# A change to a kernel

A Trainium2 kernel in raw Bass. Each change is traced through the code before it is run; then its result is given, and at the end why.

## The inputs

From the reference program:

~~~python
D_MODEL = 1024
BATCH = 1
SEQ = 256
DEPTH = 2
DEC_BATCH = 8
DEC_SEQ = 4
PAST_LEN = 1024
PAGE_SIZE = 128
SGU_GROUPS = 4
SGU_GROUP_DIM = D_MODEL // 8
SGU_DIM = SGU_GROUPS * SGU_GROUP_DIM
CHUNK = 128
MOBA_HEADS = 8
MOBA_HEAD_DIM = D_MODEL // 16
MOBA_DIM = MOBA_HEADS * MOBA_HEAD_DIM
MOBA_BLOCK = 256
MOBA_TOPK = 3
MOBA_Q_CHUNK = 32
MEM_LEN = 256
MEM_HEADS = 4
MEM_HEAD_DIM = D_MODEL // 8
MEM_DIM = MEM_HEADS * MEM_HEAD_DIM
D_FF = ((8 * D_MODEL // 3 + 255) // 256) * 256
ROPE_THETA = 10000.0
NORM_EPS = 1e-6
MASK_VALUE = -1e30
IN_SPLITS = [SGU_DIM, 2 * SGU_DIM, 2 * SGU_DIM + MOBA_DIM, 2 * SGU_DIM + 2 * MOBA_DIM, 2 * SGU_DIM + 3 * MOBA_DIM, 2 * SGU_DIM + 3 * MOBA_DIM + MEM_DIM]
IN_COLS = IN_SPLITS[-1] + 3 * D_MODEL
kernel_name = "hybrid_gmlp_moba_memory_decoder_step"
~~~

The reference program's inputs, by name, type and shape:

~~~text
x_prompt: float32 [1, 256, 1024]
x_sample: float32 [8, 4, 1024]
mem_prompt: float32 [1, 256, 1024]
cache_k: float32 [2, 80, 128, 8, 64]
cache_v: float32 [2, 80, 128, 8, 64]
cache_mem_k: float32 [2, 8, 256, 4, 128]
cache_mem_v: float32 [2, 8, 256, 4, 128]
page_table: int32 [8, 8]
ffn1_norm: float32 [2, 1024]
ffn1_w1: float32 [2, 1024, 2816]
ffn1_w3: float32 [2, 1024, 2816]
ffn1_w2: float32 [2, 2816, 1024]
mix_norm: float32 [2, 1024]
w_in: float32 [2, 1024, 6144]
sgu_ln_g: float32 [2, 512]
sgu_ln_b: float32 [2, 512]
sgu_w: float32 [2, 4, 128, 128]
sgu_b: float32 [2, 4, 128]
mem_norm: float32 [2, 1024]
w_mem_kv: float32 [2, 1024, 1024]
w_a_out: float32 [2, 512, 1024]
w_b_out: float32 [2, 512, 1024]
w_c_out: float32 [2, 512, 1024]
w_o: float32 [2, 1024, 1024]
ffn2_norm: float32 [2, 1024]
ffn2_w1: float32 [2, 1024, 2816]
ffn2_w3: float32 [2, 1024, 2816]
ffn2_w2: float32 [2, 2816, 1024]
final_norm: float32 [1024]
~~~

## The kernel

This version passes the check below. Parts that the changes do not touch are left out, as marked.

~~~python
from contextlib import ExitStack
import numpy as np
import concourse.bass as bass
from concourse import mybir
F32 = mybir.dt.float32
F32R = mybir.dt.float32r
I32 = mybir.dt.int32
ALU = mybir.AluOpType
ACT = mybir.ActivationFunctionType
AX = mybir.AxisListType
P = 128
D = 1024
KD = D // P
SEQ, DEC_B, DEC_T = 256, 8, 4
NS = DEC_B * DEC_T
T = SEQ + NS
DEPTH = 2
FF = 2816
KF = FF // P
W = 256
SGU = 512
GATE0 = 3072
MEM = 256
PAST = 1024
PAGE = 128
HD = 64
SC_MOBA = HD ** -0.5
SC_MEM = 128 ** -0.5
EPS = 1e-6
NEG = -1e30
UP = FF // W
C_ID = 0
C_COS, C_SIN = 128, 128 + T
C_CAUSAL = C_SIN + T
C_NEWMASK = C_CAUSAL + 384
C_TRIL = C_NEWMASK + 256
C_REP = C_TRIL + 128
C_BLOCKW = C_REP
C_OWN = C_BLOCKW + 4
C_ALL = C_OWN + 4
G_FFN1, G_MIX, G_FFN2, G_MEM, G_FINAL, G_LNG, G_LNB, G_ALL = 0, 16, 32, 48, 64, 72, 80, 88
def constants():
# ... lines 43 to 45 left out
    pos = np.concatenate([np.arange(SEQ), np.tile(PAST + np.arange(DEC_T), DEC_B)]).astype(np.float32)
# ... lines 47 to 64 left out
HEADS = 12
LAYER_UNITS = 224
U_MEM, U_QK, U_SLOT, U_GA, U_BRB, U_WO, U_FFN2 = 68, 76, 84, 100, 140, 148, 156
DOWN_NK = [8, 8, 6]
SLOT_TILES = [8, 9, 2, 3, 0, 1, 10, 11]
def gate_steps():
    def pair(b, g):
        return [(b, g, 0), (b, g, 1)]
    a3, c3 = [("a", 3, None)], [("c", 3, None)]
    return (pair("A", 0) + pair("A", 1) + [("a", 0, None)] + pair("A", 2) + [("a", 1, None)] + pair("A", 3) + [("a", 2, None)]
            + [("C", 0, 0)] + a3 + [("C", 0, 1)] + pair("C", 1) + [("c", 0, None)] + pair("C", 2) + [("c", 1, None)]
            + pair("C", 3) + [("c", 2, None)] + pair("B", 0) + pair("B", 1) + [("B", 2, 0)] + c3 + [("B", 2, 1)] + pair("B", 3))
STEPS = gate_steps()
N_STEPS = len(STEPS)
WO_ORDER = [(0, 0), (1, 0), (0, 1), (1, 1), (2, 0), (2, 1), (3, 0), (3, 1)]
def step_unit(n):
    return U_GA + sum(1 if k in "ABC" else 2 for k, _, _ in STEPS[:n])
def layer_units():
    def tile(name, t, k0=0, nk=KD):
        return [(name, t, k0 + h * nk // 2, nk // 2) for h in range(2)]
    def ffn(f):
        u = []
        for i in range(UP):
            u += tile(f"ffn{f}_w1", i) + tile(f"ffn{f}_w3", i)
        for t in range(12):
            u += tile(f"ffn{f}_w2", t // 3, 8 * (t % 3), DOWN_NK[t % 3])
        return u
    def gate(kind, g):
        return tile("w_in", g + (GATE0 + "ABC".index(kind) * D) // W)
# ... lines 94 to 111 left out
UNITS = layer_units()
N_UNITS = DEPTH * LAYER_UNITS
NR, NH = 6, 4
def kh_of(n):
    return UNITS[n % LAYER_UNITS][3]
RES = 48
RES_FFN, RES_MEM, RES_Q, RES_K, RES_TILES, RES_GATE = 13, 2, 1, 1, 4, 4
Q_K, Q_MK, Q_MV, Q_V, QUADS = 0, 16, 20, 24, 40
HOMES = (["X", "Y", "Q0", "Q1", "Q2", "Q3", "Y", "Q0", "Q1", "Q2", "Q3", "W", "Y", "Q0", "Q1", "Q2"]
         + ["Q3", "W", "Q0", "Q1"] * 2 + [("W", "Q0", "Q1", "Q2", "Y")[i % 5] for i in range(16)])
HELD = 8
HOME_NAMES = ("X", "Y", "Q0", "Q1", "Q2", "Q3", "W")
QUAD_STEP = {Q_MK + i: 4 for i in range(4)}
QUAD_STEP.update({Q_MV + i: 9 + 2 * (i // 2) for i in range(4)})
QUAD_STEP.update({Q_V + i: 13 + 2 * (i // 2) + i // 8 for i in range(16)})
def quad_unit(q):
    return U_SLOT + (q | 3) if q < Q_MK else step_unit(QUAD_STEP[q] + 1) - 1
FIRST_LOAD = {0: 46, 1: 52, 2: 74, 3: 77, 4: 79, 5: 81, 11: 96}
def load_after(q):
    if q in FIRST_LOAD:
        return FIRST_LOAD[q]
    prev = max(p for p in range(q) if HOMES[p] == HOMES[q])
    free = quad_unit(prev)
    if q == Q_V + 3:
        free = step_unit(13) - 1
    if q == Q_V + 4:
        free = step_unit(14) - 1
    return free + NR
def by_pool(q):
    return 8 <= q < Q_MK or q >= Q_V + 8
def quad_use(L, q):
    mine = [p for p in range(QUADS) if HOMES[p] == HOMES[q] and by_pool(p) == by_pool(q)]
    return HOMES[q], L * len(mine) + mine.index(q) + 1
def user_before(L, q):
    prev = [p for p in range(q) if HOMES[p] == HOMES[q]]
    if prev:
        return QUADS * L + prev[-1] + 1
    return (QUADS * (L - 1) + max(p for p in range(QUADS) if HOMES[p] == HOMES[q]) + 1) if L else 0
PAIR_OUT = {4: 0, 6: 2, 8: 4, 9: 6}
def turn_of(h):
    return h % 3 if h < 8 else h % 2
def bank_uses():
    def layer(L):
        u = [("rs1", 0)] if L == 0 else []
        u += [("kS0", 0), ("vr0", 2), ("vr1", 3), ("kS1", 1),
              ("vr2", 2), ("newS", 2), ("nT", 2), ("kS2", 0), ("ln1", 3), ("ln2", 3), ("pTa0", 2), ("pTb0", 3),
              ("pTn0", 1), ("kS3", 1), ("vn0", 2), ("vn1", 3), ("sgu0", 3)]
        for n in range(HEADS + 2):
            u += [("S0", 0), ("S1", 2), ("sgu1", 1), ("sgu2", 3), ("sgu3", 2)] if n == 0 else []
            u += [("ms", 3)] if n == 4 else []
            u += [("mpT", 3)] if n == 7 else []
            u += [("mo0", 3)] if n == 9 else []
            u += [("mo1", 3)] if n == 11 else []
            u += [(f"moT{n - 12}", 0)] if n in (12, 13) else []
            u += [("oG0", 3)] if n == 13 else []
            u += [(f"O{PAIR_OUT[n]}", 2)] if n in PAIR_OUT else [(f"O{n - 2}", 2)] if n >= 10 else []
            u += [(f"S{n + 1}", 0), (f"S{n + 2}", 2)] if n in (1, 3, 5) else [(f"S{n + 1}", 0)] if 8 <= n + 1 < HEADS else []
            u += [(f"PT{n - 1}", 1)] if 1 <= n <= HEADS else []
        u += [("pTa1", 0), ("pTb1", 1), ("pTn1", 2), ("oT0", 0), ("oG1", 3), ("oT1", 0)]
        return [(f"{n}.{L}", b) for n, b in u]
    return [x for L in range(DEPTH) for x in layer(L)] + [("rsf", 0)]
def number_banks():
    n, f, table, fills = [0] * 4, [0] * 4, {}, {}
    for name, b in bank_uses():
        n[b] += 1
        table[name] = (b, n[b])
        if name.split(".")[0] not in BY_QUADS:
            f[b] += 1
            fills[name] = f[b]
    return table, fills
POOL_SUMS = ("memsum.0", "rsm.0", "rs2.0", "rs1.1", "rsm.1", "rs2.1")
BY_QUADS = ("kS0", "kS1", "kS2", "kS3", "ms", "mo0", "mo1", "oG0", "oG1")
TILED = ("ffn1_w1", "ffn1_w3", "ffn1_w2", "ffn2_w1", "ffn2_w3", "ffn2_w2", "w_in", "w_mem_kv", "w_a_out", "w_b_out",
         "w_c_out", "w_o")
def tiled(w):
    depth, rows, cols = w.shape
    return np.ascontiguousarray(w.reshape(depth, rows // P, P, cols // W, W).transpose(0, 3, 2, 1, 4))
def build(nc, A):
    st = ExitStack()
    base = [16512]
    def at(name, shape, dt, offset):
        return nc.alloc_sbuf_tensor_at(name, shape, dt, offset=offset)
    def room(nbytes):
        o = base[0]
        base[0] += (nbytes + 31) // 32 * 32
        assert base[0] <= 229344, base[0]
        return o
    def sb(name, shape, dt=F32):
        return at(name, shape, dt, room(int(np.prod(shape[1:])) * 4))
    def sem(name):
        return st.enter_context(nc.semaphore(name))
# ... lines 203 to 216 left out
    hl = sb("h_lo", [P, KF, T], F32R)
    cst = sb("consts", [P, C_ALL])
    gains = sb("gains", [P, G_ALL])
    memn = sb("memn_T", [P, KD, MEM])
    u_at = base[0]
    u_t = sb("u_T", [P, 4, T])
    gv = sb("gv_T", [P, 4, T])
    qk_at = base[0]
    qk = sb("qk_T", [P, 8, T])
    cq_at = base[0]
    cq = sb("cq_T", [P, 4, T])
    rows_at = base[0]
    rows_a = sb("rows_a", [P, 3, 512])
    vrows_at = base[0]
    vrows = sb("v_rows", [P, 2, 512])
    vnew = sb("v_new_by_pair", [P, P])
    new_PT1 = sb("new_probs_T1", [P, P])
    mkT = sb("mk_T", [P, 4, MEM])
    mvrow = sb("mv_rows", [P, 2, 512])
    wmT = sb("sgu_wT", [P, 4, P])
    sgb = sb("sgu_bias", [P, 4, P])
    sil_at = base[0]
    sil = sb("sil", [P, 2, T])
    hf = sb("hf", [P, 2, T])
    scaled = sb("scaled", [P, 2, T])
    rstd_at = base[0]
    rstd = sb("rstd", [P, T])
    sqs = sb("square_sums", [P, T])
    totals = sb("column_totals", [P, T])
    w4 = sb("sgu_w_first", [P, DEC_T, 4, DEC_T])
    mixed = sb("sample_mixed", [P, 4, DEC_B, DEC_T])
    mixed_j = sb("sample_product", [P, 4, DEC_B, DEC_T])
    stat = sb("stat", [P, 96])
    ptab = sb("page_ids", [1, DEC_B * 8], I32)
    ones_t = sb("ones", [P, P])
    ones = ones_t[:]
    eps_t = sb("eps", [P, 1])
    soft2 = sb("soft2", [P, 2, 256])
    soft_at = base[0]
    soft = [sb(f"soft{i}", [P, 2, 256]) for i in range(2)] + [soft2]
    ptp = [sb(f"probs_T{i}", [P, 4, P]) for i in range(2)]
    ptp.append(at("probs_T2", [P, 4, P], F32, u_at + 4608))
    tail_hi, tail_lo = hh_at + 8 * T * 4, hl_at + 8 * T * 4
    S = at("scores", [P, 2, PAST + P], F32, tail_lo)
    PT = at("past_probs_T", [P, 9, P], F32, tail_lo + 9216)
    new_T = S[:, 1, 768:1024]
    new_PT = [PT[:, 8, :], new_PT1[:]]
    PB = 2048
# ... lines 265 to 270 left out
        "Q3": [hh_at + 4608, hh_at + 4608 + PB, hl_at + 4608, hl_at + 4608 + PB],
        "W": [work_at + PB * e for e in range(4)],
    }
    page = {b: [at(f"page_{b}_{e}", [P, 512], F32, o) for e, o in enumerate(page_at[b])] for b in HOME_NAMES}
    mem_h = at("mem_hi", [P, KD, MEM], F32R, u_at)
    mem_l = at("mem_lo", [P, KD, MEM], F32R, qk_at)
    memsq = at("mem_squares", [P, KD, MEM], F32, u_at)
    mrstd = at("mem_rstd", [P, MEM], F32, vrows_at + PB)
    qbd_both = at("q_blockdiag", [P, 2, 4, 4, 32], F32, sil_at)
    qbd = [qbd_both[:, g] for g in range(2)]
    acc = at("merged", [P, KD, T], F32, u_at)
    yout = at("y_out", [P, KD, T], F32, qk_at)
    gsil = [at(f"gate_sigmoid{i}", [P, 2, T], F32, rows_at + 2304 * i) for i in range(2)]
    sig_b = [at("gate_b01", [P, 4, T], F32, cq_at), at("gate_b23", [P, 4, T], F32, sil_at)]
    lnsq = at("ln_square", [P, 4, T], F32, rows_at)
    mem_pt = at("mem_probs_T", [P, 4, P], F32, rstd_at)
    smem = at("mem_scores", [P, 2, 256], F32, tail_lo)
    ident = cst[:, C_ID:C_ID + P]
    epsc = eps_t[:]
    res = st.enter_context(nc.psum_tensor("res", [P, 4, 512], F32))
    gb = st.enter_context(nc.psum_tensor("gb", [P, 4, 512], F32))
    def rs(s, n=T):
        return res[:, 2 * s:2 * s + 2, 0:n]
    raw_loaded = [sem(f"raw_loaded{u}") for u in range(NR)]
    first_raw, first_hi, first_lo = sem("first_unit_raw"), sem("first_unit_hi"), sem("first_unit_lo")
    hi_done, lo_done, w_used = sem("hi_done"), sem("lo_done"), sem("w_used")
# ... lines 297 to 306 left out
    sgw_ready, ya_ready, y_hi, y_lo = sem("sgu_w_masked"), sem("ya_ready"), sem("y_hi"), sem("y_lo")
# ... lines 308 to 318 left out
    def loaded(q):
        return (pool_loaded if by_pool(q) else page_loaded)[HOMES[q]]
# ... lines 321 to 327 left out
    def bk(name):
        return gb[:, banks[name][0], :]
    def fill(name):
        return filled[banks[name][0]], fills[name]
    def own_heads(name):
        return bk(name)[:, 0:P].rearrange("p (b c x) -> p c b x", b=4, c=4)
    def own_scale(i):
        return stat[:, 72 + 4 * i:76 + 4 * i]
    pair_rows = [S[:, 0, 1024:1152], S[:, 0, 512:640], S[:, 0, 640:768], S[:, 1, 512:640]]
    pair_products = [S[:, 0, 512:1024], S[:, 0, 0:512], S[:, 0, 0:512], S[:, 1, 0:512]]
    def empty(name):
        return emptied[banks[name][0]], banks[name][1]
    def queries(n, qt):
        flat = soft[turn_of(n)][:].rearrange("p q k -> p (q k)")
        at_, end = ((0, 128), (128, 384))[qt] if n < 8 else ((0, 256), (256, 512))[qt]
        return flat[:, at_:end]
    def filled_of(name):
        return filled[banks[name][0]]
    def emptied_of(name):
        return emptied[banks[name][0]]
    wt = {n: A[n] for n in TILED}
# ... lines 349 to 352 left out
    def _(pe):
# ... lines 354 to 356 left out
        def claim(name):
            b, n = banks[name]
            claimed[b] += 1
            assert claimed[b] == n, name
            if n > 1:
                pe.wait_ge(emptied[b], n - 1)
        def drained(name):
            pe.wait_ge(*empty(name))
# ... lines 365 to 387 left out
        def tile(s, nk, moving, n=T, ready=None):
            for h in range(2):
                half(s, h, nk, moving, n, ready=ready)
# ... lines 391 to 406 left out
        def normed(k):
            return nh[:, k, :], nl[:, k, :]
        def sum_of(name, src, n, *ready):
            claim(name)
            pe.wait_ge(*ready)
            pe.matmul(bk(name)[:, 0:n], ones, src[:, 0, 0:n], start=True, stop=True).then_inc(filled_of(name), 1)
        def ffn(L, f):
            F = 2 * L + f - 1
# ... lines 415 to 420 left out
            for t in range(12):
                g, part = t // 3, t % 3
                nk, s = DOWN_NK[part], g % 2
                for h in range(2):
                    if g == 0:
                        pe.wait_ge(h_ready, UP * F + (8 * part + (h + 1) * nk // 2 - 1) // 2 + 1)
                    half(s, h, nk, lambda k: (hh[:, 8 * part + k, :], hl[:, 8 * part + k, :]),
                         begin=part == 0 and h == 0, end=part == 2 and h == 1)
        def transposes(name, src, dst_cols):
            claim(name)
            for d, i_ in zip(dst_cols, src):
                mm = pe.transpose(d, i_, ident[0:i_.shape[0], 0:i_.shape[0]])
            mm.then_inc(filled_of(name), 1)
        def turned_pairs(L, i, name):
            pe.wait_ge(compacted, 4 * L + i + 1)
            transposes(name, [pair_rows[i]], [bk(name)[:, 0:P]])
        def rows(name, src, t):
            c0, m = t * P, (P if t < 2 else NS)
            transposes(name, [src[:, c, c0:c0 + m] for c in range(4)], [bk(name)[0:m, c * P:(c + 1) * P] for c in range(4)])
        def key_quad(L, q, q_, name, col):
            b, use = quad_use(L, q)
            pe.wait_ge(loaded(q), 64 * use)
            for c in range(4):
                for e in range(4):
                    mm = pe.matmul(bk(name)[32 * e:32 * e + 32, col:col + P], q_[:, c, e, :],
                                   page[b][e][:, c * P:(c + 1) * P], start=c == 0, stop=c == 3)
            mm.then_inc(quad_used, 1)
        def value_quad(L, q, probs, name, begin, end):
            b, use = quad_use(L, q)
            pe.wait_ge(loaded(q), 64 * use)
            for e in range(4):
                mm = pe.matmul(bk(name)[32 * e:32 * e + 32, :], probs[:, 32 * e:32 * e + 32], page[b][e][:],
                               start=begin, stop=end)
            mm.then_inc(quad_used, 1)
        def mix(L):
            def mem_moving(k):
                return mem_h[:, k, :], mem_l[:, k, :]
            if L == 0:
                pe.wait_ge(ld_const, 16)
            def w_in_half(i):
                half((i // 2) % 2, i % 2, 8, normed)
            def keys(n):
                if n == 0:
                    pe.wait_ge(qbd_ready, 3 * L + 1)
                if n == 8:
                    pe.wait_ge(qbd_ready, 3 * L + 2)
                if n % 4 == 0:
                    claim(f"kS{n // 4}.{L}")
                key_quad(L, Q_K + n, qbd[n // 8], f"kS{n // 4}.{L}", (n % 4) * P)
# ... lines 470 to 488 left out
            for c in range(4):
                mm = pe.matmul(bk(f"vr2.{L}")[32 * c:32 * c + 32, 0:P], work[:, c, SEQ:T], ident, start=True, stop=True)
            mm.then_inc(filled_of(f"vr2.{L}"), 1)
            w_in_half(14)
            w_in_half(15)
# ... lines 494 to 498 left out
            for c in range(4):
                mm = pe.matmul(bk(f"newS.{L}")[32 * c:32 * c + 32, 0:256].rearrange("p (g m) -> p g m", g=2),
                               qk[:, 4 + c, SEQ:T], qbd_both[:, :, c].rearrange("p g e r -> p g (e r)"), start=True, stop=True)
            mm.then_inc(filled_of(f"newS.{L}"), 1)
            w_in_half(16)
            drained(f"newS.{L}")
# ... lines 505 to 514 left out
            pe.wait_ge(s_exp, 2 * L + 1)
            probs_T(L, 0, "a", 0)
            probs_T(L, 0, "b", 1)
            w_in_half(21)
            probs_T(L, 0, "n", 2)
            pe.wait_ge(vn_ready, L + 1)
            rows(f"vn0.{L}", gv, 0)
            rows(f"vn1.{L}", gv, 1)
            w_in_half(22)
            w_in_half(23)
            for i in range(12, 16):
                keys(i)
            def spatial(g):
                nm = f"sgu{g}.{L}"
                claim(nm)
                for t in range(2):
                    mm = pe.matmul(bk(nm)[:, t * P:(t + 1) * P], rows_a[:, t, g * P:(g + 1) * P], wmT[:, g, :],
                                   start=True, stop=True)
                mm.then_inc(filled_of(nm), 1)
            pe.wait_ge(sgw_ready, L + 1)
            for t in range(2):
                drained(f"vn{t}.{L}")
            spatial(0)
            gates(L, spatial)
        def probs_T(L, G, part, i):
            if part == "n":
                pe.wait_ge(new_scaled, 2 * L + G + 1)
                transposes(f"pTn{G}.{L}", [S[:, G, PAST:PAST + P]], [bk(f"pTn{G}.{L}")[:, 0:P]])
            else:
                nm = f"pT{part}{G}.{L}"
                transposes(nm, [S[:, G, (4 * i + j) * P:(4 * i + j + 1) * P] for j in range(4)],
                           [bk(nm)[:, j * P:(j + 1) * P] for j in range(4)])
        def branch(j):
            return lambda k: (hh[:, 4 * j + k, :], hl[:, 4 * j + k, :])
        def gates(L, spatial):
            def pair_scores(n):
                claim(f"S{n}.{L}")
                claim(f"S{n + 1}.{L}")
                for qt in range(2):
                    for i in range(2):
                        f = slice(HD * i, HD * i + HD)
                        mm = pe.matmul(bk(f"S{n + i}.{L}")[:, qt * P:(1 + 2 * qt) * P], qk[f, n // 2, qt * P:(qt + 1) * P],
                                       qk[f, 4 + n // 2, 0:(1 + qt) * P], start=True, stop=True)
                        if qt:
                            mm.then_inc(filled_of(f"S{n + i}.{L}"), 1)
            def mem_scores(n):
                nm = f"S{n}.{L}"
                claim(nm)
                for qt in range(2):
                    mm = pe.matmul(bk(nm)[:, qt * 256:(qt + 1) * 256], cq[:, n - 8, qt * P:(qt + 1) * P], mkT[:, n - 8, :],
                                   start=True, stop=True)
                mm.then_inc(filled_of(nm), 1)
            def head_turn(n):
                nm = f"PT{n}.{L}"
                pe.wait_ge(p_nrm, HEADS * L + n + 1)
                blocks = [0, 1, 2] if n < 8 else [0, 2, 1, 3]
                flat = soft[turn_of(n)][:].rearrange("p q k -> p (q k)")
                transposes(nm, [flat[:, b * P:(b + 1) * P] for b in blocks],
                           [bk(nm)[:, i * P:(i + 1) * P] for i in range(len(blocks))])
            def pair_out(n):
                nm = f"O{n}.{L}"
                drained(f"PT{n + 1}.{L}")
                claim(nm)
                for t in range(2):
                    for i in range(2):
                        mm = pe.matmul(bk(nm)[HD * i:HD * i + HD, t * P:SEQ], vrows[:, t, (n + i) * HD:(n + i + 1) * HD],
                                       ptp[turn_of(n + i)][:, 2 * t:2 + t, :], start=t == 0, stop=t == 1)
                mm.then_inc(filled_of(nm), 1)
            def mem_out(n):
                pt, nm, c = ptp[turn_of(n)], f"O{n}.{L}", n - 8
                drained(f"PT{n}.{L}")
                claim(nm)
                for t in range(2):
                    mm = pe.matmul(bk(nm)[:, 0:SEQ], mvrow[:, t, c * P:(c + 1) * P], pt[:, 2 * t:2 * t + 2, :],
                                   start=t == 0, stop=t == 1)
                mm.then_inc(filled_of(nm), 1)
            for t in range(3):
                drained(f"vr{t}.{L}")
            def values(n):
                G, j = n // 8, n % 8
                if j == 0:
                    claim(f"oG{G}.{L}")
                    for part in "ab":
                        drained(f"pT{part}{G}.{L}")
                value_quad(L, Q_V + n, PT[:, j, :], f"oG{G}.{L}", j == 0, j == 7)
            def turned_out(G):
                nm = f"oT{G}.{L}"
                claim(nm)
                drained(f"pTn{G}.{L}")
                pe.matmul(bk(nm)[:, 0:P], vnew[:], new_PT[G], start=True, stop=False)
                pe.wait_ge(compacted, 4 * L + 3 + G)
                pe.matmul(bk(nm)[:, 0:P], pair_rows[2 + G], ident, start=False, stop=True).then_inc(filled_of(nm), 1)
            for n in range(N_STEPS):
                kind, g, h = STEPS[n]
                assert unit[0] == LAYER_UNITS * L + step_unit(n)
                if n == 0:
                    pair_scores(0)
                if kind in "AC":
                    half(0, h, 8, normed)
                elif kind == "B":
                    half(g % 2, h, 8, normed)
                else:
                    pe.wait_ge(y_lo, 3 * L + (1 if kind == "a" else 2))
                    tile(1, 4, branch(0 if kind == "a" else 1))
                if n == 0:
                    for part in (1, 2, 3):
                        spatial(part)
                if n == 4:
                    pe.wait_ge(qbd_ready, 3 * L + 3)
                    claim(f"ms.{L}")
                    for i in range(4):
                        key_quad(L, Q_MK + i, qbd[i // 2], f"ms.{L}", i * P)
                if n == 7:
                    drained(f"ms.{L}")
                    transposes(f"mpT.{L}", [smem[:, i, t * P:(t + 1) * P] for i in range(2) for t in range(2)],
                               [bk(f"mpT.{L}")[:, i * P:(i + 1) * P] for i in range(4)])
                if n in (9, 11):
                    i = (n - 9) // 2
                    if n == 9:
# ... lines 634 to 668 left out
        for L in range(DEPTH):
# ... lines 670 to 676 left out
        for k in (6, 7):
            pe.wait_ge(sq_ready, 4 * 3 * DEPTH + k - 2)
            mm = pe.matmul(bk("rsf")[:, 0:T], ones, work[:, k, :], start=False, stop=k == 7)
        mm.then_inc(filled_of("rsf"), 1)
    @block.scalar
    def _(act):
        tiles = [0, 0]
        def done(i):
            act.wait_ge(w_used, i + 1)
        def wait(sem_value):
            act.wait_ge(*sem_value)
# ... lines 688 to 701 left out
        def taken(s):
            tiles[s] += 1
            act.wait_ge(evac[s], tiles[s])
        def take(i, s, dst, func, n=T):
            done(i)
            tiles[s] += 1
            act.activation(dst, rs(s, n), func).then_inc(evac[s], 1)
        def deviation(name):
            if name in POOL_SUMS:
                std, n = (mrstd, MEM) if name == "memsum.0" else (sqs, T)
                act.wait_ge(totals_ready, POOL_SUMS.index(name) + 1)
                act.activation(std[:], totals[:, 0:n], ACT.Sqrt, bias=epsc).then_inc(std_ready, 1)
            else:
                wait(fill(name))
                act.activation(sqs[:], bk(name)[:, 0:T], ACT.Sqrt, bias=epsc).then_inc(emptied_of(name), 1)
        def square(g):
            act.activation(work[:, 2 * g:2 * g + 2, :], x[:, 2 * g:2 * g + 2, :], ACT.Square, scale=D ** -0.5)\
                .then_inc(sq_ready, 1)
        def gained(k, gain):
            act.activation(nh[:, k, :], x[:, k, :], ACT.Copy, scale=gains[:, gain + k:gain + k + 1]).then_inc(nh_ready, 1)
        def new_x(g, s, stage, gain=None):
            act.wait_ge(x_ready, 4 * (stage - 1) + g + 1)
            if gain is not None:
                gained(2 * g, gain)
            taken(s)
            if gain is not None:
                gained(2 * g + 1, gain)
            square(g)
# ... lines 730 to 742 left out
        def final_gain(k):
            act.activation(yout[:, k, :], x[:, k, :], ACT.Copy, scale=gains[:, G_FINAL + k:G_FINAL + k + 1])\
                .then_inc(xg_ready, 1)
# ... lines 746 to 794 left out
            def normal(g):
                act.wait_ge(nf_ready, 4 * L + g + 1)
                act.activation(nh[:, 2 * g:2 * g + 2, :], work[:, 2 * g:2 * g + 2, :], ACT.Copy).then_inc(mixh_ready, 1)
            def mem_tile(t, dst):
                hi(m + 2 * t + 4)
                hi(m + 2 * t + 5)
                take(m + 2 * t + 1, t % 2, dst, ACT.Copy, MEM)
# ... lines 802 to 819 left out
            def slot(i):
                hi(v + i + 4)
            def rows_out(nm, buf, t):
                m_ = P if t < 2 else NS
                wait(fill(f"{nm}{t}.{L}"))
                act.activation(buf[0:m_, t, :], bk(f"{nm}{t}.{L}")[0:m_, :], ACT.Copy).then_inc(emptied_of(f"{nm}{t}.{L}"), 1)
# ... lines 826 to 867 left out
        def past_probs(L, G, part):
            nm = f"pT{part}{G}.{L}"
            wait(fill(nm))
            if part == "n":
                act.activation(new_PT[G], bk(nm)[:, 0:P], ACT.Copy).then_inc(emptied_of(nm), 1)
            else:
                i = "ab".index(part)
                act.activation(PT[:, 4 * i:4 * i + 4, :], bk(nm).rearrange("p (j m) -> p j m", j=4), ACT.Copy)\
                    .then_inc(emptied_of(nm), 1)
        def high(j, src):
            act.activation(hh[:, 4 * j:4 * j + 4, :], src, ACT.Copy).then_inc(y_hi, 1)
# ... lines 879 to 957 left out
        for L in range(DEPTH):
# ... lines 959 to 966 left out
    def _(dve):
        tiles = [0, 0]
        steps = [0]
        def done(i):
            dve.wait_ge(w_used, i + 1)
        def wait(sem_value):
            dve.wait_ge(*sem_value)
        def step(ins):
            ins.then_inc(dve_step, 1)
            steps[0] += 1
            dve.wait_ge(dve_step, steps[0])
        def col(a, n=1):
            return stat[:, a:a + n]
        def lo(n):
            if n >= N_UNITS:
                return
            kh = kh_of(n)
            if n == 0:
                dve.wait_ge(first_hi, 1)
                dve.tensor_tensor(wlo[0][:, 0:2, :], wraw[0][:, 0:2, :], whi[0][:, 0:2, :].bitcast(F32), ALU.subtract)\
                    .then_inc(first_lo, 1)
                dve.wait_ge(hi_done, 1)
                dve.tensor_tensor(wlo[0][:, 2:4, :], wraw[0][:, 2:4, :], whi[0][:, 2:4, :].bitcast(F32), ALU.subtract)\
                    .then_inc(lo_done, 1)
                return
            dve.wait_ge(hi_done, n + 1)
            dve.tensor_tensor(wlo[n % NR][:, 0:kh, :], wraw[n % NR][:, 0:kh, :], whi[n % NH][:, 0:kh, :].bitcast(F32),
                              ALU.subtract).then_inc(lo_done, 1)
        def taken(s):
            tiles[s] += 1
            dve.wait_ge(evac[s], tiles[s])
        def both(a):
            return a.unsqueeze(1).broadcast_to([P, 2, T])
        def low(k, F, gain):
            dve.wait_ge(nh_ready, 8 * F + k + 1)
            dve.scalar_tensor_tensor(nl[:, k, :], x[:, k, :], gains[:, gain + k:gain + k + 1], nh[:, k, :].bitcast(F32),
                                     ALU.mult, ALU.subtract).then_inc(norm_ready, 1)
        def add_to_x(i, g, s, factor):
            done(i)
            tiles[s] += 1
            for c, sem_ in ((0, x_ready), (1, evac[s])):
                xk = x[:, 2 * g + c, :]
                dve.scalar_tensor_tensor(xk, res[:, 2 * s + c, 0:T], factor, xk, ALU.mult, ALU.add).then_inc(sem_, 1)
        def add_squares(stage, g, last=3):
            dve.wait_ge(sq_ready, 4 * stage + g + 1)
            step(dve.tensor_tensor(work[:, 0:2, :], work[:, 0:2, :], work[:, 2 * g:2 * g + 2, :], ALU.add))
            if g == last:
                dve.tensor_tensor(work[:, 0, :], work[:, 0, :], work[:, 1, :], ALU.add).then_inc(sqs_ready, 1)
        def inverse_deviation(name):
            if name in POOL_SUMS:
                dve.wait_ge(std_ready, POOL_SUMS.index(name) + 1)
            else:
                wait(empty(name))
            to, std = (mrstd, mrstd) if name == "memsum.0" else (rstd, sqs)
            step(dve.reciprocal(to[:], std[:]))
        def ffn(L, f, u0, gain):
            F = 2 * L + f - 1
            def low_half(i):
                dve.wait_ge(hh_ready, UP * F + i + 1)
                dve.tensor_tensor(hl[:, 2 * i:2 * i + 2, :], hf[:], hh[:, 2 * i:2 * i + 2, :].bitcast(F32), ALU.subtract)\
                    .then_inc(h_ready, 1)
# ... lines 1028 to 1093 left out
        def mix(L):
# ... lines 1095 to 1101 left out
            def normal(g):
                for k in (2 * g, 2 * g + 1):
                    i = dve.scalar_tensor_tensor(work[:, k, :], x[:, k, :], gains[:, L * 8 + G_MIX + k:L * 8 + G_MIX + k + 1],
                                                 rstd[:], ALU.mult, ALU.mult)
                i.then_inc(nf_ready, 1)
            def normal_low(g):
                dve.wait_ge(mixh_ready, 4 * L + g + 1)
                dve.tensor_tensor(nl[:, 2 * g:2 * g + 2, :], work[:, 2 * g:2 * g + 2, :],
                                  nh[:, 2 * g:2 * g + 2, :].bitcast(F32), ALU.subtract).then_inc(mixn_ready, 1)
# ... lines 1111 to 1125 left out
            tril = cst[:, C_TRIL:C_TRIL + P].unsqueeze(1).broadcast_to([P, 4, P])
            dve.tensor_tensor(wmT[:], wmT[:], tril, ALU.mult).then_inc(sgw_ready, 1)
            tiles[0] += 2
            tiles[1] += 2
# ... lines 1130 to 1132 left out
            def rope_sin(o, shifted):
                dve.wait_ge(shifted, 128 * (L + 1))
                step(dve.tensor_tensor(qk[:, o:o + 4, :], qk[:, o:o + 4, :], sinb, ALU.mult))
            def rope_cos(o, done_):
                step(dve.tensor_tensor(work[:, o:o + 4, :], work[:, o:o + 4, :], cosb, ALU.mult))
                dve.tensor_tensor(qk[:, o:o + 4, :], qk[:, o:o + 4, :], work[:, o:o + 4, :], ALU.add).then_inc(done_, 1)
                dve.wait_ge(done_, L + 1)
            for i in range(4):
# ... lines 1141 to 1159 left out
            def slot(i):
                lo(v + i + 4)
            def key_scores(G, half):
                nm = f"kS{2 * G + half}.{L}"
                dve.wait_ge(quad_used, QUADS * L + Q_K + 8 * G + 4 * half + 4)
                blk = S[:, G, 512 * half:512 * half + 512]
                dve.tensor_scalar(blk, bk(nm), SC_MOBA, None, ALU.mult).then_inc(emptied_of(nm), 1)
                wait(empty(nm))
                step(dve.tensor_reduce(col(16 + 20 * G + 2 * half, 2), blk.rearrange("p (b k) -> p b k", b=2), AX.X, ALU.add))
            def select(G):
                b = 16 + 20 * G
                step(dve.tensor_reduce(col(b + 4), col(b, 4), AX.X, ALU.min))
                step(dve.tensor_scalar(col(b + 6, 4), col(b, 4), col(b + 4), None, ALU.is_equal))
                step(dve.tensor_tensor(col(b + 10, 4), col(b + 6, 4), cst[:, C_BLOCKW:C_BLOCKW + 4], ALU.mult))
                step(dve.tensor_reduce(col(b + 5), col(b + 10, 4), AX.X, ALU.max))
                step(dve.tensor_scalar(col(b + 14, 4), col(b + 10, 4), col(b + 5), NEG, ALU.is_equal, ALU.mult))
                for n in range(4):
                    i = dve.tensor_scalar(S[:, G, n * 256:(n + 1) * 256], S[:, G, n * 256:(n + 1) * 256], col(b + 14 + n), None,
                                          ALU.add)
                step(i)
                dve.tensor_reduce(col(b + 18), S[:, G, :], AX.X, ALU.max, negate=True).then_inc(s_max, 1)
            def new_probs(G):
                dve.wait_ge(s_exp, 2 * L + G + 1)
                step(dve.reciprocal(col(60 + G), col(16 + 20 * G + 19)))
                dve.tensor_scalar(own_scale(2 + G), cst[:, C_OWN:C_OWN + 4], col(60 + G), None, ALU.mult)
                dve.tensor_scalar(S[:, G, PAST:PAST + P], S[:, G, PAST:PAST + P], col(60 + G), None, ALU.mult)\
                    .then_inc(new_scaled, 1)
            def by_token(a, j0=0):
                return a.rearrange("p g (b t) -> p g b t", b=DEC_B)[:, :, :, j0:DEC_T]
            def sample_gating():
                v, u = by_token(gv[:, :, SEQ:T]), by_token(u_t[:, :, SEQ:T])
                for j in range(DEC_T):
                    n = DEC_T - j
                    to = mixed_j if j else mixed
                    step(dve.tensor_tensor(to[:, :, :, j:], v[:, :, :, j:j + 1].broadcast_to([P, 4, DEC_B, n]),
                                           w4[:, j, :, j:].unsqueeze(2).broadcast_to([P, 4, DEC_B, n]), ALU.mult))
                    if j:
                        step(dve.tensor_tensor(mixed[:, :, :, j:], mixed[:, :, :, j:], mixed_j[:, :, :, j:], ALU.add))
                step(dve.tensor_tensor(mixed[:], mixed[:], sgb[:, :, 0:DEC_T].unsqueeze(2).broadcast_to([P, 4, DEC_B, DEC_T]),
                                       ALU.add))
                dve.tensor_tensor(u, u, mixed[:], ALU.mult)
            taken(0)
            taken(1)
            slot(0)
            slot(1)
            rope_sin(4, k_shifted)
            slot(2)
            rope_cos(4, rope_k)
            slot(3)
            key_scores(0, 0)
            slot(4)
            slot(5)
            slot(6)
# ... lines 1213 to 1218 left out
            step(dve.tensor_tensor(scaled[:], gv[:, 0:2, :], gv[:, 2:4, :], ALU.add))
            dve.tensor_tensor(scaled[:, 0, :], scaled[:, 0, :], scaled[:, 1, :], ALU.add).then_inc(ln_sum, 1)
            nm = f"nT.{L}"
            wait(fill(nm))
            dve.scalar_tensor_tensor(S[:, :, PAST:PAST + P], bk(nm)[:, 0:2 * P].rearrange("p (g k) -> p g k", g=2), SC_MOBA,
                                     cst[:, C_NEWMASK:C_NEWMASK + 2 * P].rearrange("p (g k) -> p g k", g=2),
                                     ALU.mult, ALU.add).then_inc(emptied_of(nm), 1)
            wait(empty(nm))
            slot(8)
# ... lines 1228 to 1231 left out
            dve.scalar_tensor_tensor(gv[:], bk(nm)[:, 0:T].unsqueeze(1).broadcast_to([P, 4, T]), -1.0 / SGU, gv[:],
                                     ALU.mult, ALU.add).then_inc(emptied_of(nm), 1)
            wait(empty(nm))
            dve.sem_inc(xc_ready, 1)
            slot(10)
            dve.wait_ge(lnsq_ready, L + 1)
            step(dve.tensor_tensor(lnsq[:, 0:2, :], lnsq[:, 0:2, :], lnsq[:, 2:4, :], ALU.add))
            dve.tensor_tensor(lnsq[:, 0, :], lnsq[:, 0, :], lnsq[:, 1, :], ALU.add).then_inc(ln_sum, 1)
            slot(11)
            new_probs(0)
# ... lines 1242 to 1262 left out
            def memory_queries():
                dve.wait_ge(qbd_zero, 2 * L + 2)
                for g in range(2):
                    for c in range(4):
                        i = dve.tensor_copy(qbd[g][:, c, :, 8 * c:8 * c + 4],
                                            cq[:, c, SEQ + 16 * g:SEQ + 16 * g + 16].rearrange("p (b t) -> p b t", b=4))
                i.then_inc(qbd_ready, 1)
            gates(L, select, memory_queries, new_probs)
        def y_low(L, j, nth, src):
            dve.wait_ge(y_hi, 3 * L + nth)
            dve.tensor_tensor(hl[:, 4 * j:4 * j + 4, :], src, hh[:, 4 * j:4 * j + 4, :].bitcast(F32), ALU.subtract)\
                .then_inc(y_lo, 1)
        def gates(L, select, memory_queries, new_probs):
            def spatial(g):
                nm = f"sgu{g}.{L}"
                tmp = scaled[:, g % 2, :]
                wait(fill(nm))
                dve.tensor_tensor(tmp[:, 0:SEQ].rearrange("p (t i) -> p t i", t=2),
                                  bk(nm)[:, 0:SEQ].rearrange("p (t i) -> p t i", t=2),
                                  sgb[:, g, :].unsqueeze(1).broadcast_to([P, 2, P]), ALU.add).then_inc(emptied_of(nm), 1)
                wait(empty(nm))
                return dve.tensor_tensor(u_t[:, g, 0:SEQ], u_t[:, g, 0:SEQ], tmp[:, 0:SEQ], ALU.mult)
            mask = cst[:, C_CAUSAL:C_CAUSAL + 384]
            def product(g, kind):
                k = g + (0 if kind == "a" else 4)
                dve.wait_ge(evac[0], gates_before + k + 1)
                to = acc[:, 2 * g:2 * g + 2, :]
                tiles[1] += 1
                if g == 2 and kind == "a":
                    dve.wait_ge(out_vn, 16 * (L + 1))
                if kind == "a":
                    dve.tensor_tensor(to, gsil[k % 2][:], rs(1), ALU.mult).then_inc(evac[1], 1)
                else:
                    dve.tensor_tensor(scaled[:], gsil[k % 2][:], rs(1), ALU.mult).then_inc(evac[1], 1)
                    dve.wait_ge(evac[1], tiles[1])
                    step(dve.tensor_tensor(to, to, scaled[:], ALU.add))
            def own_pairs(i, nm, last_quad):
                dve.wait_ge(quad_used, QUADS * L + last_quad)
                products = pair_products[i]
                dve.tensor_tensor(products.rearrange("p (c f) -> p c f", c=4), bk(nm).rearrange("p (c f) -> p c f", c=4),
                                  own_scale(i).unsqueeze(2).broadcast_to([P, 4, P]), ALU.mult).then_inc(emptied_of(nm), 1)
                wait(empty(nm))
                dve.tensor_reduce(pair_rows[i], products.rearrange("p (c f) -> p f c", c=4), AX.X, ALU.add)\
                    .then_inc(compacted, 1)
            def own(nm, G):
                wait(fill(nm))
                pairs = own_heads(nm)
                for hh_ in range(2):
                    lo_, hi_, t = HD * hh_, HD * hh_ + HD, slice(4 * hh_, 4 * hh_ + 4)
                    dst = qk[lo_:hi_, 0:4, SEQ + 16 * G:SEQ + 16 * G + 16].rearrange("p c (b t) -> p c b t", b=4)
                    i = dve.tensor_scalar(dst, pairs[lo_:hi_, :, :, t], 1.0, None, ALU.mult)
                i.then_inc(emptied_of(nm), 1)
            gates_before = tiles[0]
            spatial(0)
            for n in range(N_STEPS + 1):
                if n - 1 in PAIR_OUT:
                    m = PAIR_OUT[n - 1]
                    wait(fill(f"O{m}.{L}"))
                    dve.tensor_copy(qk[:, m // 2, 0:SEQ], bk(f"O{m}.{L}")[:, 0:SEQ]).then_inc(emptied_of(f"O{m}.{L}"), 1)
                if 11 <= n <= HEADS + 2:
                    nm = f"O{n - 3}.{L}"
                    wait(fill(nm))
                    dve.tensor_copy(cq[:, n - 11, 0:SEQ], bk(nm)[:, 0:SEQ]).then_inc(emptied_of(nm), 1)
                if n in (13, 14):
                    h = n - 13
                    nm = f"moT{h}.{L}"
                    wait(fill(nm))
                    dve.tensor_copy(cq[:, :, SEQ + 16 * h:SEQ + 16 * h + 16].rearrange("p c (b t) -> p c b t", b=4),
                                    own_heads(nm)[:, :, :, 0:4]).then_inc(emptied_of(nm), 1)
                if n < 8 and n % 2 == 0:
                    for h in (n, n + 1):
# ... lines 1334 to 1338 left out
                        dve.scalar_tensor_tensor(flat[:, 0:384], bk(nm)[:, 0:384], SC_MOBA, mask, ALU.mult, ALU.add)\
                            .then_inc(emptied_of(nm), 1)
                        wait(empty(nm))
                        dve.tensor_reduce(stat[:, o:o + 1], flat[:, 0:P], AX.X, ALU.max, negate=True)
                        dve.tensor_reduce(stat[:, o + 1:o + 2], flat[:, P:384], AX.X, ALU.max, negate=True).then_inc(p_max, 1)
                if 8 <= n < HEADS:
                    nm, sm, o = f"S{n}.{L}", soft[turn_of(n)], 4 * turn_of(n)
                    wait(fill(nm))
                    wait(fill(f"PT{n - 2}.{L}"))
                    dve.tensor_scalar(sm[:].rearrange("p q k -> p (q k)"), bk(nm), SC_MEM, None, ALU.mult)\
                        .then_inc(emptied_of(nm), 1)
                    wait(empty(nm))
                    dve.tensor_reduce(stat[:, o:o + 2], sm[:], AX.X, ALU.max, negate=True).then_inc(p_max, 1)
                if n in (10, 12):
                    g = (n - 10) // 2
# ... lines 1354 to 1365 left out
                    if kind in "AC":
                        lo(u + 4)
                        tiles[0] += h
                    elif kind == "B":
                        lo(u + 4)
                        tiles[g % 2] += h
                    else:
                        done(u + 1)
                        product(g, kind)
                        lo(u + 4)
                        lo(u + 5)
                if n == 0:
                    memory_queries()
                if n == 1:
                    for part in (1, 2, 3):
                        i = spatial(part)
                    i.then_inc(ya_ready, 1)
                if n == 3:
                    y_low(L, 0, 1, u_t[:])
                if n == 5:
                    dve.wait_ge(quad_used, QUADS * L + Q_MK + 4)
                    step(dve.tensor_reduce(col(64, 2), bk(f"ms.{L}").rearrange("p (g k) -> p g k", g=2), AX.X, ALU.max,
                                           negate=True))
                    dve.tensor_scalar(col(66, 2), col(64, 2), SC_MEM, None, ALU.mult).then_inc(ms_max, 1)
                if n == 7:
                    wait(empty(f"ms.{L}"))
                    step(dve.reciprocal(col(70, 2), col(68, 2)))
                    for i in range(2):
                        dve.tensor_scalar(own_scale(i), cst[:, C_OWN:C_OWN + 4], col(70 + i), None, ALU.mult)
# ... lines 1395 to 1410 left out
            def merged_low(g):
                dve.wait_ge(m_hi, 4 * L + g + 1)
                dve.tensor_tensor(hl[:, 8 + 2 * g:10 + 2 * g, :], acc[:, 2 * g:2 * g + 2, :],
                                  hh[:, 8 + 2 * g:10 + 2 * g, :].bitcast(F32), ALU.subtract).then_inc(m_lo, 1)
            for g in range(4):
# ... lines 1416 to 1419 left out
                dve.wait_ge(evac[s], tiles[s])
                dve.tensor_tensor(scaled[:], sig_b[g // 2][:, 2 * s:2 * s + 2, :], rs(s), ALU.mult).then_inc(evac[s], 1)
                taken(s)
                lo(u0 + 2 * g + 4)
                if g:
                    merged_low(g - 1)
                to = acc[:, 2 * g:2 * g + 2, :]
                dve.tensor_tensor(to, to, scaled[:], ALU.add).then_inc(m_f, 1)
                lo(u0 + 2 * g + 5)
            merged_low(3)
# ... lines 1430 to 1439 left out
        for L in range(DEPTH):
# ... lines 1441 to 1452 left out
        def load(n):
            name, t, k0, kh = UNITS[n % LAYER_UNITS]
            if n >= NR:
                sp.wait_ge(w_used, n - NR + 1)
            sp.dma_start(wraw[n % NR][:, 0:kh, :], wt[name][n // LAYER_UNITS, t][:, k0:k0 + kh, :])\
                .then_inc(raw_loaded[n % NR], 16)
        def ids_of(i, n):
            G, j = i // 8, i % 8
            _, ids = nc.values_load_multi_w_load_instructions(
                ptab[0:1, :].rearrange("o (b j) -> o b j", j=8)[:, 4 * G:4 * G + 4, j:j + n],
                engines=(mybir.EngineType.SP,), min_val=0, max_val=A["cache_k"].shape[1] - 1)
            return [[ids[e * n + k] for e in range(4)] for k in range(n)]
# ... lines 1465 to 1478 left out
        def quads_after(L, n):
            for q in range(QUADS):
                if not by_pool(q) and load_after(q) == n:
                    quad(L, q)
# ... lines 1483 to 1492 left out
        for L in range(DEPTH):
# ... lines 1494 to 1534 left out
        def zero(L, nth):
            for g in range(2):
                i = pool.memset(qbd[g][:], 0.0)
            i.then_inc(qbd_zero, 1)
# ... lines 1539 to 1545 left out
        def quad(L, q, cache):
            pool.wait_ge(quad_used, user_before(L, q))
            for e in range(4):
                pool.dma_start(page[HOMES[q]][e][:], cache[L, held[q % 8][e]]).then_inc(pool_loaded[HOMES[q]], 16)
        def total(src, n, *ready):
            pool.wait_ge(*ready)
            pool.partition_all_reduce(totals[:, 0:n], src[:, 0, 0:n], P, bass.bass_isa.ReduceOp.add).then_inc(totals_ready, 1)
        total(memsq, MEM, memsum_ready, 1)
        for L in range(DEPTH):
# ... lines 1555 to 1599 left out
ROWS_ONLY = ("cache_v", "cache_mem_v", "page_table", "sgu_b")
GAINS = (("ffn1_norm", G_FFN1, 16), ("mix_norm", G_MIX, 16), ("ffn2_norm", G_FFN2, 16), ("mem_norm", G_MEM, 16),
         ("final_norm", G_FINAL, 8), ("sgu_ln_g", G_LNG, 8), ("sgu_ln_b", G_LNB, 8))
_OUTS = [("y", (P, KD, T)), ("new_k", (DEPTH, P, 4, T)), ("new_v_p", (DEPTH, SEQ, 512)), ("new_mk", (DEPTH, P, 4, MEM)),
         ("new_mv", (DEPTH, MEM, 512)), ("new_v_s", (DEPTH, P, P)), ("new_sv", (DEPTH, P, 4, NS))]
def feature_major(rows):
    return rows.reshape(rows.shape[0], -1, P).transpose(2, 1, 0)
# ... lines 1607 to 1621 left out
def kernel(**inputs):
# ... lines 1623 to 1626 left out
    for name, a in laid_out(inputs).items():
        arrays[f"in_{name}"] = a
        args[name] = nc.dram_tensor(f"in_{name}", a.shape, mybir.dt.from_np(a.dtype), kind="ExternalInput").ap()
    for name, shape in _OUTS:
        args[name] = nc.dram_tensor(f"out_{name}", shape, F32, kind="ExternalOutput").ap()
# ... lines 1632 to 1643 left out
~~~

## The check

Each version is built for the chip and then run in the instruction-level simulator with its race detector on. The run must end, and the outputs must be finite and agree with the reference within bounds. A version can fail by a data race, a semaphore race, a deadlock, NaN or inf, wrong values, a read of memory that it has not written, or a refusal by the build. The simulator fills memory that was never written with NaN and refuses most reads of bytes that still belong to an earlier tile.

## Change 1, to the kernel above

~~~diff
--- before.py
+++ after.py
@@ -155,9 +155,9 @@
         u = [("rs1", 0)] if L == 0 else []
         u += [("kS0", 0), ("vr0", 2), ("vr1", 3), ("kS1", 1),
               ("vr2", 2), ("newS", 2), ("nT", 2), ("kS2", 0), ("ln1", 3), ("ln2", 3), ("pTa0", 2), ("pTb0", 3),
-              ("pTn0", 1), ("kS3", 1), ("vn0", 2), ("vn1", 3), ("sgu0", 3)]
+              ("pTn0", 1), ("kS3", 1), ("vn0", 2), ("vn1", 3), ("sgu01", 3)]
         for n in range(HEADS + 2):
-            u += [("S0", 0), ("S1", 2), ("sgu1", 1), ("sgu2", 3), ("sgu3", 2)] if n == 0 else []
+            u += [("S0", 0), ("S1", 2)] if n == 0 else [("sgu23", 3)] if n == 1 else []
             u += [("ms", 3)] if n == 4 else []
             u += [("mpT", 3)] if n == 7 else []
             u += [("mo0", 3)] if n == 9 else []
@@ -524,12 +524,13 @@
             w_in_half(23)
             for i in range(12, 16):
                 keys(i)
-            def spatial(g):
-                nm = f"sgu{g}.{L}"
+            def spatial(i):
+                nm = f"sgu{2 * i}{2 * i + 1}.{L}"
                 claim(nm)
-                for t in range(2):
-                    mm = pe.matmul(bk(nm)[:, t * P:(t + 1) * P], rows_a[:, t, g * P:(g + 1) * P], wmT[:, g, :],
-                                   start=True, stop=True)
+                for g in (2 * i, 2 * i + 1):
+                    for t in range(2):
+                        mm = pe.matmul(bk(nm)[:, (g % 2) * SEQ + t * P:(g % 2) * SEQ + (t + 1) * P],
+                                       rows_a[:, t, g * P:(g + 1) * P], wmT[:, g, :], start=True, stop=True)
                 mm.then_inc(filled_of(nm), 1)
             pe.wait_ge(sgw_ready, L + 1)
             for t in range(2):
@@ -616,9 +617,8 @@
                 else:
                     pe.wait_ge(y_lo, 3 * L + (1 if kind == "a" else 2))
                     tile(1, 4, branch(0 if kind == "a" else 1))
-                if n == 0:
-                    for part in (1, 2, 3):
-                        spatial(part)
+                if n == 1:
+                    spatial(1)
                 if n == 4:
                     pe.wait_ge(qbd_ready, 3 * L + 3)
                     claim(f"ms.{L}")
@@ -1273,15 +1273,15 @@
             dve.tensor_tensor(hl[:, 4 * j:4 * j + 4, :], src, hh[:, 4 * j:4 * j + 4, :].bitcast(F32), ALU.subtract)\
                 .then_inc(y_lo, 1)
         def gates(L, select, memory_queries, new_probs):
-            def spatial(g):
-                nm = f"sgu{g}.{L}"
-                tmp = scaled[:, g % 2, :]
+            def spatial(i):
+                nm, two = f"sgu{2 * i}{2 * i + 1}.{L}", slice(2 * i, 2 * i + 2)
+                tmp = scaled[:, :, 0:SEQ]
                 wait(fill(nm))
-                dve.tensor_tensor(tmp[:, 0:SEQ].rearrange("p (t i) -> p t i", t=2),
-                                  bk(nm)[:, 0:SEQ].rearrange("p (t i) -> p t i", t=2),
-                                  sgb[:, g, :].unsqueeze(1).broadcast_to([P, 2, P]), ALU.add).then_inc(emptied_of(nm), 1)
+                dve.tensor_tensor(tmp.rearrange("p g (t i) -> p g t i", t=2),
+                                  bk(nm).rearrange("p (g t i) -> p g t i", g=2, t=2),
+                                  sgb[:, two, :].unsqueeze(2).broadcast_to([P, 2, 2, P]), ALU.add).then_inc(emptied_of(nm), 1)
                 wait(empty(nm))
-                return dve.tensor_tensor(u_t[:, g, 0:SEQ], u_t[:, g, 0:SEQ], tmp[:, 0:SEQ], ALU.mult)
+                return dve.tensor_tensor(u_t[:, two, 0:SEQ], u_t[:, two, 0:SEQ], tmp, ALU.mult)
             mask = cst[:, C_CAUSAL:C_CAUSAL + 384]
             def product(g, kind):
                 k = g + (0 if kind == "a" else 4)
@@ -1313,7 +1313,6 @@
                     i = dve.tensor_scalar(dst, pairs[lo_:hi_, :, :, t], 1.0, None, ALU.mult)
                 i.then_inc(emptied_of(nm), 1)
             gates_before = tiles[0]
-            spatial(0)
             for n in range(N_STEPS + 1):
                 if n - 1 in PAIR_OUT:
                     m = PAIR_OUT[n - 1]
@@ -1375,11 +1374,10 @@
                         lo(u + 4)
                         lo(u + 5)
                 if n == 0:
+                    spatial(0)
                     memory_queries()
                 if n == 1:
-                    for part in (1, 2, 3):
-                        i = spatial(part)
-                    i.then_inc(ya_ready, 1)
+                    spatial(1).then_inc(ya_ready, 1)
                 if n == 3:
                     y_low(L, 0, 1, u_t[:])
                 if n == 5:
~~~

### Trace

1. Hunks in order.
- `bank_uses`: bank 3 gets `sgu01` after `vn1`, and `sgu23` in the n == 1 group. `sgu1` leaves bank 1, `sgu2` leaves bank 3, `sgu3` leaves bank 2.
- PE `spatial(i)`: four matmuls fill one bank, columns (g % 2)*256 + t*128; one increment of `filled[3]`. It reads `rows_a` and `wmT`.
- PE `gates`: parts 1 to 3 after step 0's matmuls go; `spatial(1)` comes after step 1's.
- DVE `spatial(i)`: 512 columns in one add into `scaled[:, :, 0:SEQ]`, one multiply into two groups of `u_t`.
- DVE `gates`: `spatial(0)` leaves the place before the loop.
- DVE loop: `spatial(0)` at n == 0 before `memory_queries`; `spatial(1).then_inc(ya_ready, 1)` at n == 1.

2. Bank numbering. Does the claim order on PE match the table? Bank 3 runs `vn0`/`vn1` neighbours, `sgu01`, `sgu23` (n == 1), `ms` (n == 4), `mpT`. PE claims `sgu01` before `gates`, `sgu23` at n == 1, `ms` at n == 4. Bank 1 runs `kS3`, then `PT0`. Bank 2 runs `vn0`, `S1`, `S3`. `assert claimed[b] == n` holds for these, and every `sgu` use raises `emptied[3]` once, matching `pe.wait_ge(emptied[b], n - 1)`. The names are not in `BY_QUADS`, so `fills` counts one for each. Closed.

3. Shapes. For i = 0 the targets are columns 0:128, 128:256, 256:384, 384:512; for i = 1 the same columns with g = 2, 3. That is 512 fp32, one full 2 KiB bank. Each matmul has `start=True, stop=True`; the Trainium skill's PSUM page says that a first matmul clears bits and not data over the bank, so finished columns survive. On DVE, `bk(nm)` becomes [P, 2, 2, 128], `sgb[:, two, :].unsqueeze(2)` broadcasts to [P, 2, 2, 128], and `tmp` has the same shape. One input is in PSUM, one in SBUF. The (g, t, i) order matches PE's columns. Legal and right.

4. Deadlock question: PE at n == 1 needs `emptied[3]` from DVE `spatial(0)`, now at n == 0 after the score block. The scores come from `pair_scores(0)`, issued by PE before step 0's half. At n == 1 `lo(u + 4)` needs `hi_done`, whose high buffer of four (`NH = 4`) is freed by step 0's unit. PE has finished that unit before its new wait. Nothing printed in this chain needs PE beyond n == 1. DVE `spatial(1)` then needs `filled` for `sgu23`, given by PE. No cycle in the printed lines.

5. `scaled` reuse. The add of `spatial(1)` overwrites what the multiply of `spatial(0)` read. The eight copies of `memory_queries` and a `lo` lie between them on the same engine, whose queue is strict FIFO; the VectorE page says that a next op starts only after the pipe empties, but also that an op which is not held starts earlier, and that a read-after-write is not safe. Within one call, `wait(empty(nm))` orders the add before the multiply. `qbd_both` starts at `sil_at` and takes 4096 bytes, while `scaled` starts 4608 bytes later, so they do not overlap.

6. `u_t` readers. `ya_ready` rises with the last multiply, and the earlier multiply precedes it on the same FIFO. `y_low(L, 0, 1, u_t[:])` at n == 3 waits for `y_hi`. The counter still rises once per layer. Closed.

7. The late PE read of `rows_a`. Who writes those bytes next? `gsil = [at(f"gate_sigmoid{i}", [P, 2, T], F32, rows_at + 2304 * i) ...]`. Per partition, `gsil[0]` occupies bytes 0 to 2303 from `rows_at`, floats 0 to 575; `gsil[1]` floats 576 to 1151. `rows_a` is [P, 3, 512] at the same `rows_at`: t = 0 is floats 0 to 511, t = 1 is 512 to 1023. `spatial(1)` reads columns 256:512, so floats 256 to 511 and 768 to 1023. The first set lies inside `gsil[0]`.

8. When is `gsil[0]` written? `STEPS` begins `("A", 0, 0), ("A", 0, 1)`, so the A gate of g = 0 is complete after step 1. The consumer `product(0, "a")` reads `gsil[0]` after `dve.wait_ge(evac[0], gates_before + k + 1)`, so ScalarE evacuates tile A0 into it. ScalarE's printed evacuation is `take(i, s, dst, func)`, which waits only `done(i)`, that is `act.wait_ge(w_used, i + 1)`, for the unit of step 1.

9. Order before the change: PE issued all of `spatial(1..3)` after step 0 and ahead of step 1's half. MATMULs start and complete in program order by the TensorE page, so step 1's `w_used` covered the reads of `rows_a`. That removed placement was the fence.

10. Order after it: at n = 1 PE executes `half(0, 1, 8, normed)`, whose completion satisfies the gate evacuation, then `if n == 1: spatial(1)`. The four reads follow the signal. Moreover `claim("sgu23")` waits for DVE's `spatial(0)`, which lies behind two heads' softmax work, so the reads can be well behind. ScalarE may write floats 0 to 575 while or before PE reads floats 256 to 511 of t = 0, partition for partition the same bytes.

11. Could another wait save it? `ya_ready` would order it, if ScalarE waited on it before the sigmoid of A0. The ScalarE gate loop and `half` are left out, so this cannot be read. `high(0, ...)` is needed only before the `("a", 0)` step at n = 4, so its wait need not precede A0's sigmoid. DVE's later waits do not delay ScalarE's first write, and its wait for `out_vn` guards `acc`. The claim of `sgu23` holds PE, not ScalarE.

12. `gsil[1]` covers the t = 1 floats 768 to 1023. It is first written for A1 after step 3, whose matmuls PE issues after `spatial(1)`; that part is ordered.

13. Forecast. Bank counts, shapes, deadlock and `u_t` close. The fault is the unordered pair of PE's `rows_a` read in `spatial(1)` and ScalarE's write of `gsil[0]`, met in layer 0 at step 1. Wrong values could follow, but the race detector should report the pair first. The remaining doubt is the unprinted ScalarE gate order.

Verdict before the run: it fails with a data race (chance of passing: 14 in 100).

### Result

The version failed with a data race.

~~~text
RaceCondition: Single-core race (core 0)
READ(rows_a_78) without proper synchronization with prior op WRITE(gate_sigmoid0_142) which is Activation instruction #195, but this READ is only synchronized with Activation instructions through #189.
Prior Instruction I-12764 : ACT Activation wait:S[w_used]>=102 out=[dt.float32@gate_sigmoid0_142_set:[[576, 128], [1, 576]]] in=[dt.float32@res_set:[[2048, 128], [512, 2], [1, 288]], 0, 1, 0] func=ActivationFunctionType.Sigmoid  update:S[evac0]++1
Current Instruction I-3067 :  PE Matmult wait:S[bank_emptied3]>=6 out=[dt.float32@gb_set+1536:[[2048, 128], [1, 128]]] in=[dt.float32@sgu_wT_84_set+256:[[512, 128], [1, 128]], dt.float32@rows_a_78_set+256:[[1536, 128], [1, 128]]] start_tensor_calc=True stop_tensor_calc=True tile_size=(128, 128) tile_position=(0, 0) 
~~~

## Trying a fix

Steps 8 to 10 found this: Activation #195, waiting for `w_used` >= 102, writes `gate_sigmoid0`, while I-3067, waiting for `bank_emptied3` >= 6, reads `rows_a` from float 256. The repair must issue `spatial(1)` before step 1's half raises `w_used` to 102.

~~~diff
--- before.py
+++ after.py
@@ -611,4 +611,6 @@
                 if n == 0:
                     pair_scores(0)
+                if n == 1:
+                    spatial(1)
                 if kind in "AC":
                     half(0, h, 8, normed)
@@ -618,6 +620,4 @@
                     pe.wait_ge(y_lo, 3 * L + (1 if kind == "a" else 2))
                     tile(1, 4, branch(0 if kind == "a" else 1))
-                if n == 1:
-                    spatial(1)
                 if n == 4:
                     pe.wait_ge(qbd_ready, 3 * L + 3)
~~~

All four reads of `rows_a` now precede unit 101's matmuls, whose `w_used` count releases the sigmoid. The claim order in bank 3 stays. The new risk is a cycle: the claim waits for DVE's `spatial(0)`. What DVE waits for in its loop up to there, the scores of `pair_scores(0)` and the fill of `sgu01`, PE issues before the claim. The left-out ScalarE order likely fits, but remains a doubt, as does a race hidden so far. Chance of passing: 85 in 100.

The patched version passed the check.

The run confirms that the new order removes the race and builds no deadlock; the patched version was not run on a chip. The patch cures the fault. The merged banks stay, but the place of `spatial(1)` behind step 1's matmuls is given up, so PE waits for DVE's `spatial(0)` before them. The forecast guessed at the left-out ScalarE order. The try's "must" is too strict: a ScalarE wait for the fill of `sgu23` before that Sigmoid would also order the pair, but it belongs in lines not printed, and whether it would close a cycle cannot be read.

## Why change 1 failed

The rule, from the code and the TensorE page of the Trainium skill: MATMULs start and complete in program order, so of the matmuls a completion count covers only the one that raises it and those issued before that one. Before the change that order alone protected the bytes of `rows_a` that `spatial(1..3)` reads under `gsil[0]`; before the Sigmoid into it ScalarE had no wait of its own for those reads.

On a chip. The architecture page of the Trainium skill calls unsynchronised access by two engines a real hazard, and gate values could enter the spatial sums.

The trace in hindsight. Steps 7 to 10 decided it and hold. Step 2 is false in "Bank 3 runs `vn0`/`vn1` neighbours": `vn0` is in bank 2, and only `vn1` is in bank 3. The wait value is unaffected: `vr1`, `ln1`, `ln2`, `pTb0`, `vn1` and `sgu01` make six uses of bank 3 before `sgu23`. Step 11 left the unprinted ScalarE order open; the message shows that the Sigmoid, whose printed wait is for step 1's unit, wrote before this read, so it did not wait for the read. The patched version also bears out step 4: the wait for DVE's `spatial(0)` ends even when PE meets it before step 1's matmuls. Whether the failing version gives wrong values in an output was not shown, since its run stopped at the race.

To carry over. When matmuls are moved later past a step whose completion count frees an overlaid buffer, list every tile that shares their operand's bytes and check that its writer's wait still covers the moved reads.
